# A change to a kernel

A Trainium2 kernel in raw Bass. Each change is traced through the code before it is run; then its result is given, and at the end why.

## The inputs

From the reference program:

~~~python
D_MODEL = 1024
BATCH = 1
SEQ = 256
DEPTH = 2
ATTN_WIDTH = D_MODEL // 2
HEAD_DIM = 64
N_ATTN_HEADS = ATTN_WIDTH // HEAD_DIM
DILATED_PATTERNS = ((128, 1), (512, 4), (2048, 16))
REL_BUCKETS = 32
REL_MAX_DISTANCE = 1024
SSM_WIDTH = D_MODEL - ATTN_WIDTH
SSM_GROUP = 16
SSM_GROUPS = SSM_WIDTH // SSM_GROUP
SSM_STATE = 64
STEP_MIN = 1e-3
STEP_MAX = 1e-1
PEER_HEADS = 8
PEER_KEYS = 128
PEER_EXPERTS = PEER_KEYS * PEER_KEYS
PEER_QUERY_DIM = 128
PEER_TOPK = 16
PEER_CHUNK = 128
EPS = 1e-6
NEG_INF = -1e30
kernel_name = "hybrid_dilated_attn_s5_peer_encoder"
_drawn_inputs = setup_inputs
def setup_inputs(seed: int = 0) -> dict:
    key = jax.random.key(seed)
    ks = jax.random.split(key, 24)
    f32 = jnp.float32
    def nrm(k, shape, scale):
        return jax.random.normal(k, shape, f32) * scale
    mix_in = 3 * ATTN_WIDTH + SSM_WIDTH
    ssm_shape = (DEPTH, 2, SSM_GROUPS, SSM_STATE)
    return {
        "x": nrm(ks[0], (BATCH, SEQ, D_MODEL), 1.0),
        "w_in": nrm(ks[1], (DEPTH, D_MODEL, mix_in), D_MODEL ** -0.5),
        "w_out": nrm(ks[2], (DEPTH, D_MODEL, D_MODEL), D_MODEL ** -0.5),
        "rel_bias": nrm(ks[3], (REL_BUCKETS, N_ATTN_HEADS), 0.5),
        "g_attn": 1.0 + nrm(ks[4], (DEPTH, ATTN_WIDTH), 0.05),
        "g_ssm": 1.0 + nrm(ks[5], (DEPTH, SSM_WIDTH), 0.05),
        "norm_mix": 1.0 + nrm(ks[6], (DEPTH, D_MODEL), 0.05),
        "norm_ffn": 1.0 + nrm(ks[7], (DEPTH, D_MODEL), 0.05),
        "lam_re": -0.5 + nrm(ks[8], ssm_shape, 0.01),
        "lam_im": math.pi * jnp.arange(SSM_STATE, dtype=f32) + nrm(ks[9], ssm_shape, 0.01),
        "log_step": jax.random.uniform(ks[10], (DEPTH, 2, SSM_GROUPS), f32,
                                       minval=math.log(STEP_MIN), maxval=math.log(STEP_MAX)),
        "b_re": nrm(ks[11], (DEPTH, 2, SSM_GROUPS, SSM_STATE, SSM_GROUP), (2 * SSM_GROUP) ** -0.5),
        "b_im": nrm(ks[12], (DEPTH, 2, SSM_GROUPS, SSM_STATE, SSM_GROUP), (2 * SSM_GROUP) ** -0.5),
        "c_re": nrm(ks[13], (DEPTH, 2, SSM_GROUPS, SSM_GROUP, SSM_STATE), (2 * SSM_STATE) ** -0.5),
        "c_im": nrm(ks[14], (DEPTH, 2, SSM_GROUPS, SSM_GROUP, SSM_STATE), (2 * SSM_STATE) ** -0.5),
        "d_skip": nrm(ks[15], (DEPTH, SSM_WIDTH), 1.0),
        "w_glu": nrm(ks[16], (DEPTH, SSM_WIDTH, 2 * SSM_WIDTH), SSM_WIDTH ** -0.5),
        "w_query": nrm(ks[17], (DEPTH, D_MODEL, PEER_HEADS * PEER_QUERY_DIM), D_MODEL ** -0.5),
        "sub_keys": nrm(ks[18], (DEPTH, 2, PEER_HEADS, PEER_KEYS, PEER_QUERY_DIM // 2),
                         (PEER_QUERY_DIM // 2) ** -0.5),
        "expert_u": nrm(ks[19], (DEPTH, PEER_EXPERTS, D_MODEL), D_MODEL ** -0.5),
        "expert_v": nrm(ks[20], (DEPTH, PEER_EXPERTS, D_MODEL), PEER_HEADS ** -0.5),
        "norm_final": 1.0 + nrm(ks[21], (D_MODEL,), 0.05),
    }
def setup_inputs(seed=0):
    import zlib
    import numpy as np
    out = dict(_drawn_inputs(seed))
    spreads = {}
    factors = {}
    for name, (base, spread) in spreads.items():
        noise = np.random.default_rng([zlib.crc32(name.encode()), seed]).standard_normal(out[name].shape)
        drawn = base * np.exp(spread * noise) if base else spread * noise
        out[name] = __import__('jax').numpy.asarray(drawn.astype(out[name].dtype))
    for name, factor in factors.items():
        out[name] = (out[name] * factor).astype(out[name].dtype)
    return out
~~~

## The kernel

This version passes the check below. Parts that the changes do not touch are left out, as marked.

~~~python
import concourse.bass as bass
from concourse import mybir
from contextlib import ExitStack
F32 = mybir.dt.float32
F32R = mybir.dt.float32r
U32 = mybir.dt.uint32
ALU = mybir.AluOpType
ACT = mybir.ActivationFunctionType
AX = mybir.AxisListType
P = 128
D = 1024
S = 256
DEPTH = 2
AW = 512
HD = 64
NH = 8
NQ = 4
DC = D // P
TT = S // P
NT = 8
PAIRS = NT // 2
# ... lines 22 to 36 left out
EARLY = HEAD_UPS * PH
AHEAD = 8
HOT = 4
SLOTS = 6
# ... lines 41 to 48 left out
assert HOT * BATCHES * PK == 2 * D
assert EARLY % 8 == 0 and (PK - EARLY) % 8 == 0
def encoder(nc, x, w_in, w_out, w_glu, w_query, keys, expert_u, expert_v, rel_bias, gains,
            norm_final, ssm_par, ssm_b, ssm_c, consts, bucket_rows, out):
    ctx = ExitStack()
    with ctx:
        def sb(name, shape, dt=F32):
            return ctx.enter_context(nc.sbuf_tensor(name, shape, dt))
        def sem(name):
            return ctx.enter_context(nc.semaphore(name))
        cst = sb("cst", [P, NCONST])
        ident, antiident, iota = cst[:, 0:P], cst[:, P:2 * P], cst[:, 2 * P:3 * P]
# ... lines 61 to 63 left out
        g_mix, g_ffn, g_cat, d_skip = gain[:, 0:8], gain[:, 8:16], gain[:, 16:24], gain[:, 24:28]
        tiny = sb("tiny", [P, 4])
        eps_c, half_pi_c, one_c = tiny[:, 0:1], tiny[:, 1:2], tiny[:, 2:3]
# ... lines 67 to 69 left out
        h_hl = sb("h_hl", [P, 2, DC, S], F32R)
        u_hl = [sb(f"u_hl{i}", [P, 2, DC, P], F32R) for i in range(2)]
        v_hl = [sb(f"v_hl{i}", [P, 2, D], F32R) for i in range(2)]
        w_hl = [sb(f"w_hl{i}", [P, 2, S], F32R) for i in range(2)]
        u_raw = [sb(f"u_raw{i}", [P, DC, P]) for i in range(2)]
        v_raw_all = sb("v_raw", [P, 2 * D])
        v_raw = [v_raw_all[:, i * D:(i + 1) * D] for i in range(2)]
# ... lines 77 to 83 left out
        early_hl = [u_hl[0][:, :, :, :], u_hl[1][:, :, :, :]] + [
            v_hl[i][:, :, :].rearrange("p r (k n) -> p r k n", k=DC) for i in range(2)]
# ... lines 86 to 94 left out
        xs_f = take(TT * D)
        xs = xs_f.rearrange("p (a n) -> p a n", a=TT)
        w_slot_f = take(DC * 512)
        w_slot = w_slot_f.rearrange("p (m k n) -> p m k n", k=DC, m=4)
        w_glu_sb = w_slot_f.rearrange("p (k n) -> p k n", k=4)
# ... lines 100 to 102 left out
        ssm = slots.rearrange("p (a n) -> p a n", a=TT)
        v_sb = take(TT * P).rearrange("p (a n) -> p a n", a=TT)
        attn = take(TT * AW).rearrange("p (a n) -> p a n", a=TT)
        bias_f = take(NH * 3 * P)
        FIRST_READ = -(-at[0] // S)
        bias = bias_f.rearrange("p (h n) -> p h n", h=NH)
        big = at[0]
        tab = take(2 * NT * S).rearrange("p (s n t) -> p s n t", s=2, n=NT)
        turn_f = take(SLOTS * 2 * S)
        state = turn_f.rearrange("p (s r t) -> p s r t", s=SLOTS, r=2)
# ... lines 113 to 119 left out
        w_out_sb = arena[:, big:big + DC * D].rearrange("p (k n) -> p k n", k=DC)
        xn = arena[:, big + DC * D:big + DC * D + TT * D].rearrange("p (a n) -> p a n", a=TT)
        b_f = take(NT * 2 * P)
        b_sb = b_f.rearrange("p (n r m) -> p n r m", n=NT, r=2)
        mixT = b_f.rearrange("p (k t) -> p k t", k=DC)
        c_sb0 = take(3 * NT * 32).rearrange("p (j n m) -> p j n m", j=3, n=NT)
        probs_f = take(4 * S)
        probs = probs_f.rearrange("p (s t) -> p s t", s=4)
        c_tmp = take(4 * NT * 32).rearrange("p (j n m) -> p j n m", j=4, n=NT)
        angle_t = probs_f.rearrange("p (n j) -> p n j", j=32)
        pT = take(2 * S).rearrange("p (s a t) -> p s a t", s=2, a=TT)
        yT = take(4 * S).rearrange("p (k t) -> p k t", k=4)
# ... lines 132 to 135 left out
        stat = take(32)
        stat_end = at[0]
        hT_f = take(DC * S)
        hT = hT_f.rearrange("p (k t) -> p k t", k=DC)
        mixn = hT_f.rearrange("p (a n) -> p a n", a=TT)
        wq_slot = b_f.rearrange("p (s k n) -> p s k n", s=2, k=DC)
        at[0] = big + DC * D + TT * D + NT * 2 * P
        assert big + DC * D + TT * D >= EARLY * S
# ... lines 144 to 166 left out
        gfin = arena[:, TT * D:TT * D + D]
# ... lines 168 to 175 left out
        ps = ctx.enter_context(nc.psum_tensor("ps", [P, 8, 512], F32))
        toep_d = nc.dram_tensor("toep_scratch", [NH, TOEP], F32, kind="Internal")
        x_d = nc.dram_tensor("x_scratch", [P, TT * D], F32, kind="Internal")
# ... lines 179 to 190 left out
        s_rms = sem("s_rms")
# ... lines 192 to 209 left out
        s_v_sb = sem("s_v_sb")
        s_turns = sem("s_turns")
        s_tab = sem("s_tab")
        s_c = sem("s_c")
        s_bu = sem("s_bu")
        s_pp = sem("s_pp")
        s_drive = sem("s_drive")
        s_state = sem("s_state")
        s_outs = sem("s_outs")
        s_outc = sem("s_outc")
        s_y = sem("s_y")
        s_ysum = sem("s_ysum")
        s_yT = sem("s_yT")
        s_score = sem("s_score")
        s_max = sem("s_max")
        s_exp = sem("s_exp")
        s_ptr = sem("s_ptr")
        s_pT = sem("s_pT")
        s_pv = sem("s_pv")
        s_attn = sem("s_attn")
        s_wglu = sem("s_wglu")
        s_wout = sem("s_wout")
        s_glu = sem("s_glu")
        s_sig = sem("s_sig")
        s_ssm = sem("s_ssm")
        s_mixn = sem("s_mixn")
        s_mixtr = sem("s_mixtr")
        s_mixT = sem("s_mixT")
        s_wo = sem("s_wo")
        s_x1 = sem("s_x1")
        s_spill = sem("s_spill")
        s_wq = [sem(f"s_wq{i}") for i in range(2)]
        s_q = sem("s_q")
        s_qh = sem("s_qh")
        s_sc = sem("s_sc")
        s_sc_sb = sem("s_sc_sb")
        s_sc_used = sem("s_sc_used")
        s_topd = sem("s_topd")
        s_gexp = sem("s_gexp")
        s_sel = sem("s_sel")
        s_seltr = sem("s_seltr")
# ... lines 251 to 276 left out
        def col(ap, i, n=1):
            return ap[:, bass.ds(i, n)]
        def over(ap, n):
            return ap.unsqueeze(1).broadcast_to([ap.shape[0], n, ap.shape[1]])
        @block.sync
        def _(sp):
# ... lines 283 to 288 left out
            overlap = bass.AP(toep_d, 0, [[1, P], [TOEP, NH], [1, 3 * P]])
            def load_u(l, c, s):
                sp.dma_start(u_raw[s][:, :, :], expert_u[bass.ds(l * PK + c, 1), :, :]
                             .rearrange("o p n -> (o p) n").rearrange("p (k n) -> p k n", k=DC)).then_inc(s_u_ld[s], 16)
            def load_v(l, c, dst, signal):
                sp.dma_start(dst, expert_v[bass.ds(l * PK + c, 1), :, :]
                             .rearrange("o p n -> (o p) n")).then_inc(signal, 16)
            def load_w(it, kind, n, signal):
                sp.dma_start(w_slot[:, kind:kind + n, :, :],
                             w_in[bass.ds(it, 1), :, kind * D:(kind + n) * D].rearrange("o p n -> (o p) n")
                             .rearrange("p (m k n) -> p m k n", m=n, k=DC)).then_inc(signal, 16)
            def load_c(it):
                sp.dma_start(c_raw, ssm_c[bass.ds(it, 1), :, :].rearrange("o p n -> (o p) n")
                             .rearrange("p (n r m) -> p n r m", n=NT, r=2)).then_inc(s_c_ld, 16)
            def load_b(it, half):
                sp.wait_ge(s_bu, NT * it + 4 + 4 * half)
                n = NT * P
                sp.dma_start(b_f[:, half * n:(half + 1) * n],
                             ssm_b[bass.ds(it, 1), :, half * n:(half + 1) * n].rearrange("o p n -> (o p) n"))\
                    .then_inc(s_b_ld[half], 16)
            def first_load(l, part):
# ... lines 310 to 316 left out
                else:
                    sp.dma_start(gain[:, :], gains[bass.ds(l, 1), :, :].rearrange("o p n -> (o p) n"))\
                        .then_inc(s_gain, 16)
                    sp.wait_ge(s_toep_d, 16)
                    sp.dma_start(bias, overlap).then_inc(s_bias, 16)
            def layer(l, more):
                sp.wait_ge(s_layer, 1 + l)
                sp.dma_start(par, ssm_par[bass.ds(l, 1), :, :, :].rearrange("o p k n -> (o p) k n"))\
                    .then_inc(s_par, 16)
                with sp.Fori(0, NQ - 1) as q:
                    it = l * NQ + q
                    load_b(it, 0)
                    sp.wait_ge(s_proj, 3 * it + 4)
                    load_w(it + 1, 3, 1, s_w_u)
                    load_b(it, 1)
                    sp.wait_ge(s_proj, 3 * it + 5)
                    sp.sem_inc(s_w_free, 1)
                    load_w(it + 1, 0, 2, s_w_qk)
                    sp.wait_ge(s_c_tmp, 1 + it + 1)
                    load_c(it + 1)
                    sp.wait_ge(s_proj, 3 * it + 6)
                    load_w(it + 1, 2, 1, s_w_v)
                load_b(l * NQ + NQ - 1, 0)
                load_b(l * NQ + NQ - 1, 1)
# ... lines 341 to 349 stand in the diff
                sp.wait_ge(s_ysum, 1 + NQ * (l + 1))
                for k in range(4):
                    first_u(k)
                sp.wait_ge(s_x1, TT * (l + 1))
                sp.dma_start(x_d.ap(), xs_f).then_inc(s_spill, 16)
                def load_head(h, s):
                    ih = l * PH + h
                    sp.dma_start(wq_slot[:, s, :, :], w_query[bass.ds(ih, 1), :, :]
                                 .rearrange("o p n -> (o p) n").rearrange("p (k n) -> p k n", k=DC))\
                        .then_inc(s_wq[s], 16)
                    sp.dma_start(key_slot[:, s, :], keys[bass.ds(ih, 1), :, :]
                                 .rearrange("o p n -> (o p) n")).then_inc(s_wq[s], 16)
                def next_u(c, s):
                    sp.wait_ge(s_u_lo, l * PK + c - 1)
                    load_u(l, c, s)
                def next_v(c, s):
                    sp.wait_ge(s_v_lo, l * PK + c - 1)
# ... lines 367 to 369 left out
                def early_u(c, k):
                    sp.dma_start(early_raw[k], expert_u[bass.ds(l * PK + c, 1), :, :]
# ... lines 372 to 430 left out
        def _(pe):
# ... lines 432 to 436 left out
            def transposes(src, a, sem_done):
                for c in range(DC):
                    m = pe.transpose(ps[:, 2 * a + c // 4, (c % 4) * P:(c % 4 + 1) * P],
                                     src[:, a, c * P:(c + 1) * P], ident)
                    if c % 4 == 3:
                        m.then_inc(sem_done, 1)
            with pe.Fori(0, DEPTH) as l:
# ... lines 444 to 447 left out
                def project(q, kind, lo, hi):
                    it = l * NQ + q
                    if lo == 0 and kind == 3:
                        pe.wait_ge(s_w_u, 16 * (it + 1))
                        pe.wait_ge(s_v_sb, 1 + it)
# ... lines 453 to 458 left out
                    if kind == 2:
                        for a in range(lo, hi):
                            for k in range(DC):
                                m = pe.matmul(ps[:, 1, a * P:(a + 1) * P], hT[:, k, a * P:(a + 1) * P],
                                              w_slot[:, 2, k, :], start=(k == 0), stop=(k == DC - 1))
                    else:
                        o = {3: S, 0: 0, 1: S}[kind]
                        for k in range(lo, hi):
                            m = pe.matmul(ps[:, 1, o:o + S], w_slot[:, kind, k, :], hT[:, k, :],
                                          start=(k == 0), stop=(k == DC - 1))
                    if hi == (TT if kind == 2 else DC) and kind != 0:
                        m.then_inc(s_proj, 1)
                def b_pair(q, p):
                    it, half = l * NQ + q, p // 2
                    if p % 2 == 0:
                        pe.wait_ge(s_b_ld[half], 16 * (it + 1))
# ... lines 475 to 484 left out
                def c_pair(q, p):
# ... lines 486 to 489 left out
                    pe.wait_ge(s_outc, SLOTS + it * NT + 2 * p + 2)
                    pe.wait_ge(s_outs, SLOTS + it * NT + 2 * p + 2)
                    for j, (kind, part) in enumerate(((0, 0), (1, 1), (2, 0), (2, 1))):
                        for n in (2 * p, 2 * p + 1):
# ... lines 494 to 497 left out
                            if j == 3:
                                m.then_inc(s_y, 1)
                def scores(q, head):
                    it = l * NQ + q
                    pe.wait_ge(s_qk_sb, 1 + it + 1)
                    pe.wait_ge(s_attn, 1 + it)
                    for a in range(TT):
                        dst = ps[:, SCORE_BANK[head], a * S:(a + 1) * S]
                        pe.matmul(dst, antiident, bias[:, bass.ds(q * 2 + head, 1), P - a * P:P - a * P + S]
# ... lines 507 to 510 left out
                def prob_transposes(q, head):
# ... lines 512 to 514 left out
                    for a in range(TT):
                        for b in range(TT):
                            o = a * S + b * P
                            m = pe.transpose(ps[:, SCORE_BANK[head], o:o + P], probs[:, 2 * head + a, b * P:(b + 1) * P],
                                             ident)
                    m.then_inc(s_ptr, 1)
                def values(q, head):
                    it = l * NQ + q
                    pe.wait_ge(s_v_sb, 1 + it + 1)
# ... lines 524 to 539 left out
                    if (s, late) == (2, False):
                        prob_transposes(q, 0)
                    if (s, late) == (2, True):
                        values(q, 0)
                    if (s, late) == (3, False):
                        prob_transposes(q, 1)
                    if (s, late) == (3, True):
                        values(q, 1)
                def projections(q, s, late):
                    for kind, lo, hi in {(0, False): (), (0, True): ((3, 0, 8),), (1, False): ((0, 0, 3),),
                                         (1, True): ((0, 3, 8),), (2, False): ((1, 0, 3),), (2, True): ((1, 3, 8),),
                                         (3, False): (), (3, True): ((2, 0, 2),)}[s, late]:
                        project(q, kind, lo, hi)
                pe.wait_ge(s_hT, (2 * l + 1) * 4)
                project(0, 3, 0, DC)
                project(0, 0, 0, DC)
                b_pair(0, 0)
# ... lines 557 to 562 stand in the diff
                        attention(q, s, False)
                    if q + 1 < NQ:
                        projections(q + 1, s, False)
                    if g + 2 < NQ * PAIRS:
                        b_pair((g + 2) // PAIRS, (g + 2) % PAIRS)
                    if g:
# ... lines 569 to 605 stand in the diff
                    n = l * PK + c
                    pe.wait_ge(s_u_lo, n + 1)
                    terms = ((0, 0), (0, 1), (1, 0))
                    for k in range(DC):
                        for j, (wp, hp_) in enumerate(terms):
                            m = pe.matmul(ps[:, bank, o:o + S], hl[:, wp, k, :], h_hl[:, hp_, k, :],
                                          start=(k == 0 and j == 0), stop=(k == DC - 1 and j == 2))
                    m.then_inc(s_u_mm, 1)
                def up_early(c, k):
                    pe.wait_ge(s_gelu, 2 + l * PK + c - 1)
                    up(c, early_hl[k], 4 + k % 2, 0)
                def up_ahead(c, j, hl):
                    up(c, hl, AHEAD_BANK[j], AHEAD_HALF[j] * S)
                def down(c, s, first=False, last=False):
                    n = l * PK + c
                    pe.wait_ge(s_v_lo, n + 1)
                    pe.wait_ge(s_wt, n + 1)
                    terms = ((0, 0), (0, 1), (1, 0))
                    for a in range(TT):
                        for j, (wp, vp) in enumerate(terms):
                            for half in range(2):
                                m = pe.matmul(ps[:, 2 * a + half, :], w_hl[s][:, wp, a * P:(a + 1) * P],
                                              v_hl[s][:, vp, half * 512:(half + 1) * 512],
                                              start=(first and j == 0), stop=(last and j == 2))
                    m.then_inc(s_v_mm, 1)
                def query(h, s, nth):
                    pe.wait_ge(s_wq[s], 32 * (l * (PH // 2) + nth + 1))
                    for k in range(DC):
                        m = pe.matmul(ps[:, 6, 0:S], wq_slot[:, s, k, :], hT[:, k, :],
                                      start=(k == 0), stop=(k == DC - 1))
                    m.then_inc(s_q, 1)
                def head_scores(h, s):
# ... lines 638 to 640 left out
                    for half in range(2):
                        for a in range(TT):
                            m = pe.matmul(ps[:, half, a * PK:(a + 1) * PK],
                                          qh[half * 64:half * 64 + 64, a * P:(a + 1) * P],
                                          key_slot[half * 64:half * 64 + 64, s, :], start=True, stop=True)
# ... lines 646 to 665 left out
                for k in range(3):
                    for a in range(TT):
                        m = pe.transpose(ps[:, 2 + k // 2, (k % 2) * S + a * P:(k % 2) * S + (a + 1) * P],
                                         sel[:, k, a, :, :].rearrange("p h j -> p (h j)"), ident)
# ... lines 670 to 700 left out
                for c in range(PK - AHEAD, PK):
                    down(c, c % 2, last=(c == PK - 1))
        @block.scalar
        def _(act):
# ... lines 705 to 708 left out
            def table_of(func):
                act.drain()
                act.activation(fence[0:1, 0:1], fence[0:1, 1:2], func)
# ... lines 712 to 716 left out
            def squares(src, n, j, scratch):
                return act.activation(scratch[:, 0:n], src, ACT.Square, accum_out=stat[:, j:j + 1])
            with act.Fori(0, DEPTH) as l:
                table_of(ACT.Sqrt)
                act.wait_ge(s_layer, 1 + l)
                for a in range(TT):
                    act.wait_ge(s_xin, 16 * (a + 1))
                    squares(xs[:, a, :], D, a, turn_f)
                    act.drain()
                    act.activation(stat[:, 2 + a:3 + a], stat[:, a:a + 1], ACT.Sqrt, bias=eps_c,
                                   scale=1.0 / D).then_inc(s_rms, 1)
# ... lines 728 to 731 left out
                act.activation(sm[:, 9, :], sm[:, 7, :], ACT.Sin, scale=TWO_PI_BELOW)
                act.activation(sm[:, 8, :], sm[:, 7, :], ACT.Abs)
                act.drain()
                act.activation(sm[:, 10, :], sm[:, 8, :], ACT.Sin, scale=-TWO_PI_BELOW, bias=half_pi_c)\
                    .then_inc(s_p3, 1)
                def angles(g):
                    tiles = slice(g % PAIRS * 2, g % PAIRS * 2 + 2)
                    act.wait_ge(s_turns, l * NQ * PAIRS + g + 1)
                    act.activation(tab[:, 1, tiles, :], tab[:, 0, tiles, :], ACT.Abs)
                    act.drain()
                    act.activation(tab[:, 0, tiles, :], tab[:, 0, tiles, :], ACT.Sin, scale=TWO_PI_BELOW)
                    act.activation(tab[:, 1, tiles, :], tab[:, 1, tiles, :], ACT.Sin, scale=-TWO_PI_BELOW,
                                   bias=half_pi_c).then_inc(s_tab, 1)
# ... lines 745 to 751 left out
                def copy_qk(q):
                    act.wait_ge(s_proj, 3 + 3 * (l * NQ + q) + 2)
                    act.activation(qT, ps[:, 1, 0:S], ACT.Copy, scale=HD ** -0.5)
                    act.activation(kT, ps[:, 1, S:2 * S], ACT.Copy).then_inc(s_qk_sb, 1)
                def copy_v(q):
                    act.wait_ge(s_proj, 3 + 3 * (l * NQ + q) + 3)
                    act.wait_ge(s_pv, 1 + l * NQ + q)
                    act.activation(v_sb, ps[:, 1, 0:S].rearrange("p (a n) -> p a n", a=TT), ACT.Copy)\
                        .then_inc(s_v_sb, 1)
                def copy_c(q):
                    it = l * NQ + q
                    act.wait_ge(s_c_tmp, 1 + it + 1)
                    if q >= 2:
                        act.wait_ge(s_y, 4 + (it - 1) * NT)
                    act.activation(c_sb[q % 2][:, 0, :, :], c_tmp[:, 0, :, :], ACT.Copy)
                    act.activation(c_sb[q % 2][:, 1, :, :], c_tmp[:, 0, :, :], ACT.Copy, scale=-1.0)
                    act.activation(c_sb[q % 2][:, 2, :, :], c_tmp[:, 2, :, :], ACT.Copy).then_inc(s_c, 1)
                def exps(q, head):
                    act.wait_ge(s_max, (l * NQ + q) * 2 + head + 1)
                    for a in range(TT):
                        s = 2 * head + a
                        m = act.activation(probs[:, s, :], ps[:, SCORE_BANK[head], a * S:(a + 1) * S], ACT.Exp,
                                           bias=stat[:, 8 + s:9 + s], accum_out=stat[:, 12 + s:13 + s])
# ... lines 775 to 779 left out
                def gelu_y(q):
                    act.drain()
                    act.wait_ge(s_ysum, 1 + l * NQ + q + 1)
                    fenced(ACT.Gelu)
                    act.activation(yT[:, q, :], ysum[:, 1, :], ACT.Gelu).then_inc(s_yT, 1)
# ... lines 785 to 791 left out
                for q in range(NQ):
                    more = q + 1 < NQ
                    angles(q * PAIRS + 3)
                    if more:
                        copy_u(q + 1)
                    exps(q, 0)
                    exps(q, 1)
                    if q:
                        gelu_y(q - 1)
                    if more:
                        angles(q * PAIRS + 4)
                    copy_probs(q, 0)
                    if more:
                        angles(q * PAIRS + 5)
                        copy_qk(q + 1)
                    copy_probs(q, 1)
                    if more:
# ... lines 809 to 828 stand in the diff
                    act.activation(u_hl[s][:, 0, :, :], u_raw[s][:, :, :], ACT.Copy).then_inc(s_u_hi, 1)
                def high_early(c, k, nth, free=True):
                    if k < 2:
                        act.wait_ge(s_u_ld[k], 16 * (l * U_LD + nth + 1))
                    else:
                        act.wait_ge(s_uv_ld[k - 2], 16 * (l * EARLY_LD + nth + 1))
                    if free:
                        act.wait_ge(s_u_mm, 2 + l * PK + c - 3)
                    act.activation(early_hl[k][:, 0, :, :], early_raw[k].rearrange("p (k n) -> p k n", k=DC),
                                   ACT.Copy).then_inc(s_u_hi, 1)
                def high_ahead(j):
                    act.wait_ge(s_u_ld[j % 2], 16 * (l * U_LD + EARLY_LD + j // 2 + 1))
                    act.wait_ge(s_u_mm, 2 + l * PK + EARLY + j - 3)
                    act.activation(early_hl[j % 4][:, 0, :, :], u_raw[j % 2][:, :, :], ACT.Copy).then_inc(s_u_hi, 1)
                act.wait_ge(s_u_mm, 2 + l * PK)
                high_early(0, 0, 0, False)
                high_early(1, 1, 0, False)
                table_of(ACT.Sqrt)
                for a in range(TT):
                    act.wait_ge(s_x1, TT * l + a + 1)
                    squares(xs[:, a, :], D, a, probs_f)
                    act.drain()
                    act.activation(stat[:, 2 + a:3 + a], stat[:, a:a + 1], ACT.Sqrt, bias=eps_c,
                                   scale=1.0 / D).then_inc(s_rms, 1)
# ... lines 853 to 859 left out
                def gelu_early(c, s):
# ... lines 861 to 863 left out
                    act.activation(gates[:, bass.ds(c, 1), :].rearrange("p o t -> p (o t)"), ps[:, 4 + s, 0:S],
# ... lines 865 to 881 left out
                def head(h, s, following, nth, last=False):
                    for j in range(HEAD_UPS):
                        c, k = h * HEAD_UPS + j, s * HEAD_UPS + j
                        if not last or j < HEAD_UPS - 3:
# ... lines 886 to 901 left out
                head(PH - 1, 1, False, 3 * PH // 2 - 3, last=True)
# ... lines 903 to 910 left out
                def hot_second(t):
# ... lines 912 to 914 left out
                    for j in range(HOT):
                        o = t * HOT + j
                        act.activation(apart[:, j, :], iota, ACT.Square, scale=-1.0, bias=sel_T[:, 1, o:o + 1])
                    act.drain()
                    act.activation(hot2[t % 3], apart[:, :, :], ACT.Relu, scale=-1.0, bias=one_c)\
# ... lines 920 to 947 left out
                last = (PK - EARLY) // 8 - 1
                with act.Fori(0, last) as i:
                    for j in range(8):
                        late(i, j, True)
                for j in range(8):
                    late(last, j, False)
            table_of(ACT.Sqrt)
            act.wait_ge(s_layer, 1 + DEPTH)
            for a in range(TT):
                if a:
                    act.drain()
                squares(xs[:, a, :], D, a, turn_f)
            act.drain()
            act.activation(stat[:, 2:4], stat[:, 0:2], ACT.Sqrt, bias=eps_c, scale=1.0 / D).then_inc(s_rms, 1)
        @block.vector
        def _(dve):
            dve.memset(rel_sb, 1.0).then_inc(s_relones, 1)
            dve.memset(fence[:, :], 0.0)
            dve.memset(eps_c, EPS)
# ... lines 967 to 972 left out
            for counter in (s_outc, s_outs):
                dve.sem_inc(counter, SLOTS)
            dve.sem_inc(s_proj, 3)
            dve.sem_inc(s_y, 4)
            dve.sem_inc(s_bu, NT)
            for counter in (s_layer, s_c, s_c_tmp, s_qk_sb, s_v_sb, s_attn, s_pT, s_pv, s_ysum, s_yT,
                            s_ptr, s_sc, s_sc_sb, s_sc_used):
                dve.sem_inc(counter, 1)
            def tt(o, a, b, op):
                return dve.tensor_tensor(o, a, b, op)
            with dve.Fori(0, DEPTH) as l:
                def normed(a, count):
                    dve.wait_ge(s_rms, count)
                    dve.reciprocal(stat[:, 4 + a:5 + a], stat[:, 2 + a:3 + a])
                    dve.drain()
                    dve.tensor_scalar(xn[:, a, :], xs[:, a, :], stat[:, 4 + a:5 + a], None, ALU.mult)\
                        .then_inc(s_xn, 1)
                def gained(dst, a, g, transposed, count, done):
                    for j in range(2):
                        dve.wait_ge(transposed, count + 2 * a + j + 1)
                        tt(dst[:, 4 * j:4 * j + 4, a * P:(a + 1) * P],
                           ps[:, 2 * a + j, :].rearrange("p (c t) -> p c t", c=4),
                           g[:, 4 * j:4 * j + 4].unsqueeze(2).broadcast_to([P, 4, P]), ALU.mult).then_inc(done, 1)
# ... lines 996 to 998 left out
                for a in range(TT):
                    gained(hT, a, g_mix, s_tr, 8 * l, s_hT)
# ... lines 1001 to 1024 left out
                def wide(i):
                    return sm[:, i, :].unsqueeze(2).broadcast_to([P, n_all, 32])
# ... lines 1027 to 1036 left out
                def block_turns(g):
                    q, p = divmod(g, PAIRS)
# ... lines 1039 to 1041 left out
                    a_part = some[:, :, 0:16].unsqueeze(3).broadcast_to(shape)
# ... lines 1043 to 1047 left out
                    b_part = b_some.unsqueeze(2).broadcast_to(shape)
# ... lines 1049 to 1052 left out
                    if q:
                        done = SLOTS + l * NQ * NT + 2 * (g - PAIRS + 1)
                        dve.wait_ge(s_outc, done)
                        dve.wait_ge(s_outs, done)
# ... lines 1057 to 1059 left out
                    tt(tab[:, 0, tiles, :], turns_ps, tab[:, 1, tiles, :], ALU.subtract).then_inc(s_turns, 1)
                def two(j, n):
                    return over(tab[:, j, n % NT, :], 2)
                def turn_in(q, n):
                    s, it = n % 2, l * NQ + q
                    if s == 0:
                        dve.wait_ge(s_tab, it * PAIRS + n // 2 + 1)
                    dve.wait_ge(s_bu, NT + it * NT + n + 1)
                    dve.wait_ge(s_drive, it * NT + n + 1)
                    dve.wait_ge(s_outc, it * NT + n + 1)
                    dve.wait_ge(s_outs, it * NT + n + 1)
                    src = ps[:, 5 + s, :].rearrange("p (r t) -> p r t", r=2)
                    tt(state[:, (q * NT + n) % SLOTS, :, :], src, two(1, n), ALU.mult)
                    tt(turn2[:, s, :, :], src, two(0, n), ALU.mult).then_inc(s_pp, 1)
                def scan(q, n):
                    it, z = l * NQ + q, state[:, (q * NT + n) % SLOTS, :, :]
                    dve.wait_ge(s_drive, 2 + it * NT + n + 1)
                    r_all = ps[:, MAG_BANK, q * NT + n:q * NT + n + 1].broadcast_to([P, S])
# ... lines 1078 to 1080 left out
                def row_max(q, head):
                    dve.wait_ge(s_score, (l * NQ + q) * 2 + head + 1)
                    dve.tensor_reduce(stat[:, 8 + 2 * head:10 + 2 * head],
                                      ps[:, SCORE_BANK[head], :].rearrange("p (a n) -> p a n", a=TT), AX.X, ALU.max,
                                      negate=True).then_inc(s_max, 1)
                def attn_out(q):
                    dve.wait_ge(s_pv, 1 + l * NQ + q + 1)
                    dve.reciprocal(stat[:, 24:28], stat[:, 12:16])
                    dve.drain()
                    for s in range(4):
                        m = dve.tensor_scalar(attn[:, s % 2, (q * 2 + s // 2) * HD:(q * 2 + s // 2 + 1) * HD],
                                              ps[:, 2, s * HD:(s + 1) * HD], stat[:, 24 + s:25 + s], None,
                                              ALU.mult)
                    m.then_inc(s_attn, 1)
                def y_sum(q):
                    it = l * NQ + q
                    dve.wait_ge(s_y, 4 + (it + 1) * NT)
# ... lines 1098 to 1100 left out
                    dve.wait_ge(s_yT, 1 + it)
# ... lines 1102 to 1119 left out
                dve.reciprocal(den, den)
# ... lines 1121 to 1137 left out
                for g in range(NQ * PAIRS):
                    q, s = divmod(g, PAIRS)
                    if g + 1 < NQ * PAIRS:
                        for j in range(2):
                            turn_in((g + 1) // PAIRS, (g + 1) % PAIRS * 2 + j)
                    if g == 0:
                        dve.tensor_copy(ps[:, MAG_BANK, n_all:n_all + (NQ * NT - 2 * FIRST_PAIRS) * 16]
                                        .rearrange("p (n b) -> p n b", b=16), angle[:, 2 * FIRST_PAIRS:, 16:32])
                    if q and s == 1:
                        y_sum(q - 1)
                    scan(q, 2 * s)
                    if s == 1:
                        row_max(q, 0)
                    scan(q, 2 * s + 1)
                    if q and s == 0:
                        attn_out(q - 1)
                    if s == 1:
                        row_max(q, 1)
# ... lines 1156 to 1172 stand in the diff
                    m = tt(o, o, ps[:, 4 + 2 * a + half, :], ALU.add)
                    if half:
                        m.then_inc(s_x1, 1)
                def low_h(a):
                    dve.wait_ge(s_hhi, TT * l + a + 1)
# ... lines 1178 to 1188 stand in the diff
                gained(hT, 0, g_ffn, s_tr, 8 * l + 4, s_hT)
                low_h(0)
                add_x(1, 1)
                normed(1, 6 * l + 6)
                gained(hT, 1, g_ffn, s_tr, 8 * l + 4, s_hT)
                low_h(1)
                def top16(src, spare, vals, idx):
                    for a, b, v, i in zip(src, spare, vals, idx):
                        dve.max(v[:, 0:8], a)
                    dve.drain()
                    for a, b, v, i in zip(src, spare, vals, idx):
                        dve.match_replace(b, v[:, 0:8], a, LOWEST)
                        dve.max_index(i[:, 0:8], v[:, 0:8], a)
                    dve.drain()
                    for a, b, v, i in zip(src, spare, vals, idx):
                        dve.max(v[:, 8:16], b)
# ... lines 1205 to 1208 left out
                with dve.Fori(0, PH) as h:
# ... lines 1210 to 1218 left out
                    tt(cand, t16[:, 0, :, :].unsqueeze(3).broadcast_to([P, TT, 16, 16]),
                       t16[:, 1, :, :].unsqueeze(2).broadcast_to([P, TT, 16, 16]), ALU.add)
# ... lines 1221 to 1227 left out
                    tt(sel[:, 2, :, bass.ds(h, 1), :].rearrange("p a o j -> p a (o j)"), top,
                       top[:, :, 0:1].broadcast_to([P, TT, TOPK]), ALU.subtract)
# ... lines 1230 to 1232 left out
                    tt(pick_r, rank_f.unsqueeze(2).broadcast_to([P, 4 * TOPK, TOPK]), over(iota16, 4 * TOPK), ALU.is_equal)
                    dve.drain()
                    for b in range(2):
                        tt(pick[:, b, :, :, :], pick[:, b, :, :, :],
                           i16[:, b, :, :].unsqueeze(2).broadcast_to([P, TT, TOPK, TOPK]), ALU.mult)
                    dve.drain()
                    for b in range(2):
                        dve.tensor_reduce(sel[:, b, :, bass.ds(h, 1), :].rearrange("p a o j -> p a (o j)"),
# ... lines 1241 to 1246 left out
                dve.reciprocal(gsum, gsum)
                dve.drain()
                tt(sel[:, 2, :, :, :], sel[:, 2, :, :, :], gsum.unsqueeze(3).broadcast_to([P, TT, PH, TOPK]),
                   ALU.mult).then_inc(s_sel, 1)
                def hot_rows(t):
                    b = t % BATCHES
                    dve.wait_ge(s_hot_free, l * N_BATCH + t + 1)
                    tt(hot1[b], ps[:, 3, iota_ps_cols].unsqueeze(1).broadcast_to([P, HOT, PK]),
                       sel_T[:, 0, t * HOT:(t + 1) * HOT].unsqueeze(2).broadcast_to([P, HOT, PK]),
                       ALU.is_equal).then_inc(s_hot1, 1)
                    if t % 2 == 0:
                        dve.wait_ge(s_hot_free, l * N_BATCH + t + 2)
                        tt(hot2[t % 3], ps[:, 3, iota_ps_cols].unsqueeze(1).broadcast_to([P, HOT, PK]),
                           sel_T[:, 1, t * HOT:(t + 1) * HOT].unsqueeze(2).broadcast_to([P, HOT, PK]),
# ... lines 1261 to 1290 left out
                def weights_early(c, s):
                    dve.wait_ge(s_v_mm, 2 + l * PK + c - 1)
                    g = gates[:, bass.ds(c, 1), :].rearrange("p o t -> p (o t)")
# ... lines 1294 to 1296 left out
                def weights(c, s):
# ... lines 1298 to 1300 left out
                    g = gates[:, bass.ds(c, 1), :].rearrange("p o t -> p (o t)")
# ... lines 1302 to 1324 left out
                for a in range(TT):
                    for half in range(2):
                        o = xs[:, a, half * 512:(half + 1) * 512]
                        m = tt(o, o, ps[:, 2 * a + half, :], ALU.add)
                m.then_inc(s_layer, 1)
            dve.wait_ge(s_rms, 6 * DEPTH + 1)
            dve.reciprocal(stat[:, 4:6], stat[:, 2:4])
            dve.wait_ge(s_gfin, 16)
            dve.drain()
            for a in range(TT):
                m = dve.scalar_tensor_tensor(xn[:, a, :], xs[:, a, :], stat[:, 4 + a:5 + a], gfin,
# ... lines 1336 to 1338 left out
        def _(pool):
            def tt(o, a, b, op):
                return pool.tensor_tensor(o, a, b, op)
            def low_early(l, c, k):
                pool.wait_ge(s_u_hi, l * PK + c + 1)
                tt(early_hl[k][:, 1, :, :], early_raw[k].rearrange("p (k n) -> p k n", k=DC),
# ... lines 1345 to 1349 left out
            with pool.Fori(0, DEPTH) as l:
                def c_terms(q, part):
                    it = l * NQ + q
                    def f(i):
                        return sm[:, i, q * NT:(q + 1) * NT].unsqueeze(2).broadcast_to([P, NT, 32])
# ... lines 1355 to 1370 left out
                def drives(q, n):
                    s, it, z = n % 2, l * NQ + q, state[:, (q * NT + n) % SLOTS, :, :]
# ... lines 1373 to 1375 left out
                def turn_out(q, n):
                    it = l * NQ + q
                    pool.wait_ge(s_state, 2 * (it * NT + n + 1))
                    pool.wait_ge(s_y, it * NT + n + 1)
                    for dst, j, done in ((outc, 1, s_outc), (outs, 0, s_outs)):
                        tt(dst[n % 4], state[:, (q * NT + n) % SLOTS, :, :], over(tab[:, j, n, :], 2), ALU.mult)\
# ... lines 1382 to 1386 left out
                for g in range(NQ * PAIRS):
                    q, s = divmod(g, PAIRS)
                    if g + 1 < NQ * PAIRS:
                        for j in range(2):
                            drives((g + 1) // PAIRS, (g + 1) % PAIRS * 2 + j)
# ... lines 1392 to 1401 left out
                for t in range(N_BATCH):
                    pool.wait_ge(s_hot1, l * N_BATCH + t + 1)
                    tt(hot1[t % BATCHES], hot1[t % BATCHES], sel_T[:, 2, t * HOT:(t + 1) * HOT].unsqueeze(2)
                       .broadcast_to([P, HOT, PK]), ALU.mult).then_inc(s_gated, 1)
def kernel(x, w_in, w_out, rel_bias, g_attn, g_ssm, norm_mix, norm_ffn, lam_re, lam_im, log_step,
# ... lines 1407 to 1416 left out
    a_w_in = lay(w_in, (L, DC, P, 4, NQ, P), (0, 4, 2, 3, 1, 5), (L * NQ, P, DC * 512))
    a_w_out = lay(w_out, (L, DC, P, D), (0, 2, 1, 3), (L, P, DC * D))
    a_w_glu = lay(w_glu, (L, 4, P, D), (0, 2, 1, 3), (L, P, 4 * D))
    a_w_query = lay(w_query, (L, DC, P, PH, P), (0, 3, 2, 1, 4), (L * PH, P, DC * P))
    a_keys = lay(sub_keys, (L, 2, PH, PK, 64), (0, 2, 1, 4, 3), (L * PH, P, PK))
    a_u = lay(expert_u, (L, PK, PK, DC, P), (0, 1, 4, 3, 2), (L * PK, P, DC * P))
    a_v = lay(expert_v, (L, PK, PK, D), (0, 1, 2, 3), (L * PK, PK, D))
# ... lines 1424 to 1428 left out
    steps = np.broadcast_to(np.asarray(log_step)[..., None], (L, 2, 32, 64))
# ... lines 1430 to 1456 left out
    ins = {
        "x_in": np.ascontiguousarray(np.asarray(x).reshape(S, D)), "w_in": a_w_in, "w_out": a_w_out,
# ... lines 1459 to 1466 left out
    args.append(nc.dram_tensor("out_x", (S, D), F32, kind="ExternalOutput").ap())
    encoder(nc, *args)
    r = run_bass_kernel_spmd(nc, [{f"in_{k}": a for k, a in ins.items()}], core_ids=[0])
    return r.results[0]["out_x"].reshape(1, S, D)
~~~

## The check

Each version is built for the chip and then run in the instruction-level simulator with its race detector on. The run must end, and the outputs must be finite and agree with the reference within bounds. A version can fail by a data race, a semaphore race, a deadlock, NaN or inf, wrong values, a read of memory that it has not written, or a refusal by the build. The simulator fills memory that was never written with NaN and refuses most reads of bytes that still belong to an earlier tile.

## Change 1, to the kernel above

~~~diff
--- before.py
+++ after.py
@@ -341,9 +341,12 @@
                 sp.wait_ge(s_proj, 3 + (l + 1) * 3 * NQ)
                 sp.dma_start(w_glu_sb, w_glu[bass.ds(l, 1), :, :].rearrange("o p n -> (o p) n")
                              .rearrange("p (k n) -> p k n", k=4)).then_inc(s_wglu, 16)
-                sp.wait_ge(s_y, 4 + (l + 1) * NT * NQ)
-                sp.dma_start(w_out_sb, w_out[bass.ds(l, 1), :, :].rearrange("o p n -> (o p) n")
-                             .rearrange("p (k n) -> p k n", k=DC)).then_inc(s_wout, 16)
+                sp.wait_ge(s_outc, SLOTS + (l + 1) * NT * NQ)
+                sp.wait_ge(s_outs, SLOTS + (l + 1) * NT * NQ)
+                for j in range(2):
+                    sp.dma_start(w_out_sb[:, 4 * j:4 * j + 4, :],
+                                 w_out[bass.ds(l, 1), :, 4 * j * D:(4 * j + 4) * D].rearrange("o p n -> (o p) n")
+                                 .rearrange("p (k n) -> p k n", k=4)).then_inc(s_wout, 16)
                 def first_u(k):
                     sp.dma_start(early_raw[k], expert_u[bass.ds(l * PK + k, 1), :, :]
                                  .rearrange("o p n -> (o p) n")).then_inc(s_u_ld[k] if k < 2 else s_uv_ld[k - 2], 16)
@@ -557,6 +560,24 @@
                 project(0, 1, 0, DC)
                 project(0, 2, 0, TT)
                 b_pair(0, 1)
+                def glu(a, ks, last=False):
+                    for half in range(2):
+                        for k in ks:
+                            m = pe.matmul(ps[:, 2 * a + half, :], yT[:, k, a * P:(a + 1) * P],
+                                          w_glu_sb[:, k, half * AW:(half + 1) * AW],
+                                          start=(k == 0), stop=(k == 3))
+                    if last:
+                        m.then_inc(s_glu, 1)
+                def glu_ahead(s):
+                    if s == 1:
+                        pe.wait_ge(s_turns, (l + 1) * NQ * PAIRS)
+                        pe.wait_ge(s_v_sb, 1 + (l + 1) * NQ)
+                        pe.wait_ge(s_wglu, 16 * (l + 1))
+                        pe.wait_ge(s_yT, 1 + l * NQ + 2)
+                        glu(0, (0, 1))
+                    if s == 2:
+                        pe.wait_ge(s_yT, 1 + l * NQ + 3)
+                        glu(0, (2,))
                 for g in range(NQ * PAIRS):
                     q, s = divmod(g, PAIRS)
                     if s:
@@ -569,37 +590,44 @@
                         c_pair((g - 1) // PAIRS, (g - 1) % PAIRS)
                     if q + 1 < NQ:
                         projections(q + 1, s, True)
+                    else:
+                        glu_ahead(s)
                     attention(q, s, True)
                 c_pair(NQ - 1, PAIRS - 1)
-                pe.wait_ge(s_wglu, 16 * (l + 1))
-                pe.wait_ge(s_yT, 1 + NQ * (l + 1))
-                pe.wait_ge(s_attn, 1 + NQ * (l + 1))
-                for a in range(TT):
-                    for half in range(2):
-                        for k in range(4):
-                            m = pe.matmul(ps[:, 2 * a + half, :], yT[:, k, a * P:(a + 1) * P],
-                                          w_glu_sb[:, k, half * AW:(half + 1) * AW],
-                                          start=(k == 0), stop=(k == 3))
-                    m.then_inc(s_glu, 1)
-                def w_out_half(a, half):
-                    for k in range(DC):
+                def mix_transposes(a, j, bank):
+                    pe.wait_ge(s_mixn, 4 * l + 2 * j + a + 1)
+                    for c in range(4):
+                        o = (4 * j + c) * P
+                        m = pe.transpose(ps[:, bank, c * P:(c + 1) * P], mixn[:, a, o:o + P], ident)
+                    m.then_inc(s_mixtr, 1)
+                def w_out_half(a, half, j):
+                    pe.wait_ge(s_mixT, 4 * l + 2 * j + a + 1)
+                    pe.wait_ge(s_wout, 32 * l + 16 * (j + 1))
+                    for k in range(4 * j, 4 * j + 4):
                         m = pe.matmul(ps[:, 4 + 2 * a + half, :], mixT[:, k, a * P:(a + 1) * P],
                                       w_out_sb[:, k, half * 512:(half + 1) * 512],
                                       start=(k == 0), stop=(k == DC - 1))
-                    m.then_inc(s_wo, 1)
-                pe.wait_ge(s_mixn, 2 * l + 1)
-                transposes(mixn, 0, s_mixtr)
-                pe.wait_ge(s_mixT, 4 * l + 2)
-                pe.wait_ge(s_wout, 16 * (l + 1))
-                w_out_half(0, 0)
-                pe.wait_ge(s_mixn, 2 * l + 2)
-                transposes(mixn, 1, s_mixtr)
-                w_out_half(0, 1)
-                pe.wait_ge(s_mixT, 4 * l + 4)
-                w_out_half(1, 0)
+                    if j:
+                        m.then_inc(s_wo, 1)
+                pe.wait_ge(s_attn, 1 + NQ * (l + 1))
+                glu(1, (0, 1, 2))
+                mix_transposes(0, 0, 5)
+                mix_transposes(1, 0, 6)
+                pe.wait_ge(s_yT, 1 + NQ * (l + 1))
+                glu(0, (3,), True)
+                glu(1, (3,), True)
+                w_out_half(0, 0, 0)
+                w_out_half(0, 1, 0)
+                w_out_half(1, 0, 0)
+                mix_transposes(0, 1, 0)
+                w_out_half(1, 1, 0)
+                mix_transposes(1, 1, 2)
+                w_out_half(0, 0, 1)
+                w_out_half(0, 1, 1)
+                w_out_half(1, 0, 1)
                 pe.wait_ge(s_xn, 4 * l + 3)
                 transposes(xn, 0, s_tr)
-                w_out_half(1, 1)
+                w_out_half(1, 1, 1)
                 pe.wait_ge(s_xn, 4 * l + 4)
                 transposes(xn, 1, s_tr)
                 def up(c, hl, bank, o):
@@ -809,20 +837,25 @@
                         copy_c(q + 1)
                         angles(q * PAIRS + 6)
                         copy_v(q + 1)
-                gelu_y(NQ - 1)
+                act.drain()
                 act.wait_ge(s_attn, 1 + NQ * (l + 1))
                 for a in range(TT):
-                    squares(attn[:, a, :], AW, 16 + 2 * a, probs_f[:, a * AW:(a + 1) * AW])
+                    squares(attn[:, a, :], AW, 16 + a, probs_f[:, a * AW:(a + 1) * AW])
+                act.drain()
+                act.activation(stat[:, 20:22], stat[:, 16:18], ACT.Sqrt, bias=eps_c, scale=1.0 / AW)\
+                    .then_inc(s_rms, 1)
+                gelu_y(NQ - 1)
+                table_of(ACT.Sigmoid)
                 for a in range(TT):
                     act.wait_ge(s_glu, l * TT + a + 1)
                     act.activation(ssm[:, a, :], ps[:, 2 * a + 1, :], ACT.Sigmoid).then_inc(s_sig, 1)
-                    table_of(ACT.Sqrt)
-                    act.drain()
+                table_of(ACT.Sqrt)
+                for a in range(TT):
                     act.wait_ge(s_ssm, l * TT + a + 1)
-                    squares(ssm[:, a, :], AW, 17 + 2 * a, probs_f[:, a * AW:(a + 1) * AW])
-                    act.drain()
-                    act.activation(stat[:, 20 + 2 * a:22 + 2 * a], stat[:, 16 + 2 * a:18 + 2 * a], ACT.Sqrt,
-                                   bias=eps_c, scale=1.0 / AW).then_inc(s_rms, 1)
+                    squares(ssm[:, a, :], AW, 18 + a, probs_f[:, a * AW:(a + 1) * AW])
+                act.drain()
+                act.activation(stat[:, 22:24], stat[:, 18:20], ACT.Sqrt, bias=eps_c, scale=1.0 / AW)\
+                    .then_inc(s_rms, 1)
                 def high_u(c, s, nth):
                     act.wait_ge(s_u_ld[s], 16 * (l * U_LD + nth + 1))
                     act.wait_ge(s_u_mm, 2 + l * PK + c - 1)
@@ -1156,17 +1189,20 @@
                     if g + 3 < NQ * PAIRS:
                         block_turns(g + 3)
                 attn_out(NQ - 1)
+                dve.wait_ge(s_rms, 6 * l + 3)
+                dve.reciprocal(stat[:, 20:22], stat[:, 20:22])
+                dve.drain()
+                for a in range(TT):
+                    dve.tensor_scalar(mixn[:, a, 0:AW], attn[:, a, :], stat[:, 20 + a:21 + a], None, ALU.mult)\
+                        .then_inc(s_mixn, 1)
                 y_sum(NQ - 1)
-                def gated_mix(a):
+                def mixed(a, j, bank):
+                    dve.wait_ge(s_mixtr, 4 * l + 2 * j + a + 1)
+                    tt(mixT[:, 4 * j:4 * j + 4, a * P:(a + 1) * P], ps[:, bank, :].rearrange("p (c t) -> p c t", c=4),
+                       g_cat[:, 4 * j:4 * j + 4].unsqueeze(2).broadcast_to([P, 4, P]), ALU.mult).then_inc(s_mixT, 1)
+                def gated(a):
                     dve.wait_ge(s_sig, l * TT + a + 1)
                     tt(ssm[:, a, :], ps[:, 2 * a, :], ssm[:, a, :], ALU.mult).then_inc(s_ssm, 1)
-                    dve.wait_ge(s_rms, 6 * l + 2 + a + 1)
-                    r = 20 + 2 * a
-                    dve.reciprocal(stat[:, r:r + 2], stat[:, r:r + 2])
-                    dve.drain()
-                    dve.tensor_scalar(mixn[:, a, 0:AW], attn[:, a, :], stat[:, r:r + 1], None, ALU.mult)
-                    dve.tensor_scalar(mixn[:, a, AW:D], ssm[:, a, :], stat[:, r + 1:r + 2], None, ALU.mult)\
-                        .then_inc(s_mixn, 1)
                 def add_x(a, half):
                     dve.wait_ge(s_wo, 4 * l + 2 * a + half + 1)
                     o = xs[:, a, half * 512:(half + 1) * 512]
@@ -1178,11 +1214,19 @@
                     cols = slice(a * P, (a + 1) * P)
                     tt(h_hl[:, 1, :, cols], hT[:, :, cols], h_hl[:, 0, :, cols].bitcast(F32), ALU.subtract)\
                         .then_inc(s_hlo, 1)
-                gated_mix(0)
-                gained(mixT, 0, g_cat, s_mixtr, 4 * l, s_mixT)
-                gated_mix(1)
+                mixed(0, 0, 5)
+                mixed(1, 0, 6)
+                for a in range(TT):
+                    gated(a)
+                dve.wait_ge(s_rms, 6 * l + 4)
+                dve.reciprocal(stat[:, 22:24], stat[:, 22:24])
+                dve.drain()
+                for a in range(TT):
+                    dve.tensor_scalar(mixn[:, a, AW:D], ssm[:, a, :], stat[:, 22 + a:23 + a], None, ALU.mult)\
+                        .then_inc(s_mixn, 1)
+                mixed(0, 1, 0)
+                mixed(1, 1, 2)
                 add_x(0, 0)
-                gained(mixT, 1, g_cat, s_mixtr, 4 * l, s_mixT)
                 add_x(0, 1)
                 normed(0, 6 * l + 5)
                 add_x(1, 0)
~~~

### Trace

1. The diff, in order.
 - Sync: the `w_out` load now waits on `s_outc`/`s_outs` instead of `s_y`. It is split into two DMAs, both on `s_wout`.
 - PE: `glu` for a=0 starts inside the group loop (banks 0, 1). `glu(1, (0,1,2))` (banks 2, 3) runs after `s_attn`. The mix transposes go to banks 5, 6, 0, 2, and `w_out_half` is split in K over banks 4 to 7.
 - ACT: attention squares come before the last gelu; stat columns are regrouped to 16:18 and 18:20, with roots in 20:22 and 22:24.
 - DVE: the attention half of `mixn` is scaled before `y_sum(NQ - 1)`; `mixed` and `gated` replace `gated_mix`.

2. Is `w_out_sb` free when loaded? It starts at `big` and holds 8*1024 = 8192 floats. `tab` takes 4096 and `turn_f` 3072, so 1024 more lie under it, from lines left out. Full `s_outc` and `s_outs` show that Pool has finished reading `tab` and `state`. They do not show that PE has finished reading `outc`/`outs`, which the removed `s_y` wait did. Where those buffers lie is not printed, so this stays undecided.

3. Two DMAs share `s_wout`. At l=0 PE waits for 16 before j=0 and 32 before j=1; at l=1 for 48 and 64. Nothing separates the two `dma_start` calls. Can increments of the second meet the wait for 16? The Trainium skill's DMA page says each DMA's increments come from engines that finish independently, and that two DMAs in flight on one semaphore can meet the first wait early. On that rule the wait for 16 is not tied to the first half. The passing code has a similar form, `act.wait_ge(s_xin, 16 * (a + 1))`, whose issue lines are left out, so it neither clears nor convicts. This is a real suspicion of kind C.

4. `glu_ahead(1)` at g=13 writes banks 0 and 1. Bank 1 held the last v projection; `s_v_sb >= 1 + (l+1)*4` follows `copy_v(3)`. `s_turns >= (l+1)*16` follows the last `block_turns`, issued at DVE g=12. `w_glu_sb` aliases `w_slot`, and its load waits for all 12 `s_proj` of the layer. Accumulation starts at k=0 and stops at k=3, with no other group in banks 0 and 1 on the printed lines.

5. Can these waits hang? At s=1 `s_yT >= 1+4l+2` needs `gelu_y(1)`, issued at ACT q=2. At s=2 `s_yT >= 1+4l+3` needs `gelu_y(2)`, behind `exps(3, 1)`. That needs `row_max(3, 1)` at DVE g=13. The visible attention schedule transposes probabilities at (2, False), so scores are issued before it. `y_sum(2)` is also at g=13. No cycle appears.

6. `glu(1, (0,1,2))` follows `pe.wait_ge(s_attn, 1 + NQ * (l + 1))`. At l=0 that is 5, raised by `attn_out(3)`. It writes `ps[:, 2, :]` and `ps[:, 3, :]` in full, 512 columns each. Before the change PE also waited for `s_yT >= 1+NQ*(l+1)` ahead of every glu write, which follows `gelu_y(3)`, hence `s_ysum`, hence `y_sum(3)`. That wait now comes after `glu(1, (0,1,2))`.

7. Does `y_sum(3)` still read bank 2 or 3 then? On DVE it comes after `attn_out(3)`, the wait for `s_rms >= 6l+3`, a reciprocal and two scalings. Of these PE waits only for `attn_out(3)` before the new glu. If y lies in banks 2 or 3, its last read is unordered with the write.

8. Where does y lie? The `c_pair` destination and the `y_sum` source are left out, so capacity must speak.
 - Bank 1: projections, both halves. Banks 5 and 6: `turn_in` sources, whole banks.
 - Scores: TT*S = 512 columns per head, which fills a bank each if the two heads use different banks.
 - `turns_ps` has the shape of two tiles by 256 = 512 columns, one bank.
 - `MAG_BANK`: 32 + (32 - 2*FIRST_PAIRS)*16 columns. With FIRST_PAIRS = 3, as `block_turns(g + 3)` suggests, that is 448.
 - Values: `ps[:, 2, s * HD:...]`, columns 0 to 255 of bank 2.
 If no two of these share a bank, they are eight banks: 1, 5, 6, two for scores, one for turns, one for magnitudes, and 2. On that count the only gap wide enough for y, if it takes 256 columns, is columns 256 to 511 of bank 2. The split rests on hidden constants, but the placement follows if they are as their uses suggest.

9. With y there, at l=0: PE issues `c_pair(3, 3)`, sees `s_attn` = 5 and writes all of bank 2 at once. DVE is meanwhile held on `s_rms >= 3` until ACT has done two squares and a root. The glu write can land over y before `y_sum(3)` reads it. `s_y`, `s_outc` and `s_outs` order production of y, not its consumption. None of the printed waits orders this pair.

10. Banks of the new transposes. `mix_transposes(0, 0, 5)` and `(1, 0, 6)` wait for `s_mixn` 4l+1 and 4l+2, after every `turn_in`. `w_out_half(0, 1, 0)` overwrites bank 5 after `s_mixT >= 4l+1`, and `(1, 0, 0)` bank 6 after 4l+2, both past the `mixed` reads. The j=1 transposes to banks 0 and 2 wait for `s_mixn` 4l+3 and 4l+4, after both `gated` reads. `transposes(xn, ...)` follows `s_xn`, behind all these reads. Closed.

11. Counts. `s_mixn`, `s_mixtr` and `s_mixT` rise four times a layer in order (0,0), (1,0), (0,1), (1,1), matching `4*l + 2*j + a + 1`. `s_rms` rises 2+1+1+2 = 6, and DVE waits for 6l+3, 6l+4 and 6l+5 onward. `s_wo` rises only for j=1, four times, in the order `add_x` expects.

12. SBUF aliases. `mixn` lies over `hT`, whose projection reads are over by the last attention. `mixT` lies over `b_f`, whose matmuls are consumed by then. `probs_f` becomes scratch after `s_attn`, which follows the probability transposes. Root columns 20:22 are waited for before the reciprocal, and each reciprocal is followed by a drain.

13. Weighing: the strongest finding is the lost order between `y_sum(3)` and glu on bank 2, inferred through left-out bank numbers. The shared `s_wout` count comes second and later on the path; the dropped `s_y` guard is third. The forecast is a data race on PSUM. The hidden placement of y, and how strictly a shared DMA count is judged, leave room for a pass or for a semaphore race.

Verdict before the run: it fails with a data race (chance of passing: 36 in 100).

### Result

The version failed with a semaphore race.

~~~text
SemaphoreRace: PE (I-1722) waits for semaphore $153 s_wout >= 16, which can be met by SP (I-142) (incremented it to 16) and also by SP (I-143) (incremented it to 32): on hardware the wait may pass after either.
~~~

## Trying a fix

Step 3 found this fault: SP I-142 and I-143 are likely the two `w_out` half loads, both raising `s_wout` ($153), and PE I-1722 is the `j = 0` wait for 16 at `l = 0`. Each half needs its own semaphore; waiting for 32 would lose the split.

~~~diff
--- before.py
+++ after.py
@@ -229,5 +229,5 @@
         s_attn = sem("s_attn")
         s_wglu = sem("s_wglu")
-        s_wout = sem("s_wout")
+        s_wout = [sem(f"s_wout{i}") for i in range(2)]
         s_glu = sem("s_glu")
         s_sig = sem("s_sig")
@@ -347,5 +347,5 @@
                     sp.dma_start(w_out_sb[:, 4 * j:4 * j + 4, :],
                                  w_out[bass.ds(l, 1), :, 4 * j * D:(4 * j + 4) * D].rearrange("o p n -> (o p) n")
-                                 .rearrange("p (k n) -> p k n", k=4)).then_inc(s_wout, 16)
+                                 .rearrange("p (k n) -> p k n", k=4)).then_inc(s_wout[j], 16)
                 def first_u(k):
                     sp.dma_start(early_raw[k], expert_u[bass.ds(l * PK + k, 1), :, :]
@@ -603,5 +603,5 @@
                 def w_out_half(a, half, j):
                     pe.wait_ge(s_mixT, 4 * l + 2 * j + a + 1)
-                    pe.wait_ge(s_wout, 32 * l + 16 * (j + 1))
+                    pe.wait_ge(s_wout[j], 16 * (l + 1))
                     for k in range(4 * j, 4 * j + 4):
                         m = pe.matmul(ps[:, 4 + 2 * a + half, :], mixT[:, k, a * P:(a + 1) * P],
~~~

Each `s_wout[j]` rises by 16 once a layer, so `16 * (l + 1)` counts only its own half. The next layer's load follows the previous layer's waits through `s_layer`. One more semaphore must fit the 256 on the core, of which some are reserved. The main risk is a hidden data race: `glu(1, (0, 1, 2))` may overwrite y in bank 2 before `y_sum(3)` reads it, as steps 6 to 9 suspect. That placement rests on left-out lines, so a pass is only somewhat likelier than not. Chance of passing: 60 in 100.

The patched version passed the check.

The run confirms that giving each half its own count removes the semaphore race, with no second fault; the patched version was not run on a chip. The patch cures the fault: both DMAs can still be in flight together, and nothing of the change is given up. Separate semaphores were not the only cure: a wait by SP for the first half's full count before the second `dma_start` would also have ordered the increments, but the halves would no longer be in flight together. The forecast's worry about bank 2 rested, as it said, on left-out lines, and the check found no such race.

## Why change 1 failed

A count short of the total shows nothing about which of two unordered DMAs has landed: by the Trainium skill's DMA page, the counts come from engines that finish independently. An increment beyond a wait's count is safe when ordered after that wait or after the increments it counted, and here it was neither.

Before the change one DMA a layer raised the semaphore, PE waited for its full 16, and `s_layer` kept the next layer's load behind that wait. A chip could be harmed too: the page reports stale partitions read on trn2 in this pattern. Harm in this kernel is not run.

The trace in hindsight. Step 3 found the real cause and cited the right rule. It left the finding a suspicion, although both `s_wout` DMAs and the missing wait between them are printed.

Step 13 ranked a race on bank 2 first, though step 8 had placed y there only by counting banks whose numbers are not printed. A fault certain from printed lines should have stood above one inferred. The patched version keeps `glu(1, (0, 1, 2))` and its order against `y_sum(NQ - 1)`, and it passed the race detector, so the bank 2 race that steps 8 and 9 infer was not there as the checker sees it. The same holds for the dropped `s_y` guard of step 2. The last sum of step 8 is also loose: the printed columns prove no placement of y.

To carry over. When several DMAs raise one semaphore, as after a split, check each wait for less than the full total: unless the increments that it does not count are ordered after that wait or after the increments that it counts, a partial count does not show which transfer has landed. Rank such a printed fault above one that rests on unprinted bank numbers.
